# A change to a kernel

A Trainium2 kernel in raw Bass. Each change is traced through the code before it is run; then its result is given, and at the end why.

## The inputs

From the reference program:

~~~python
D_MODEL = 2048
BATCH = 1
SEQ = 256
DEPTH = 2
CHUNK = 64
N_MIXERS = 2
POOL_WINDOWS = (2, 4, 8, 16)
N_POOL_GROUPS = len(POOL_WINDOWS)
POOL_GROUP_DIM = D_MODEL // N_POOL_GROUPS
HGRN_EXPAND = 128
HGRN_HEADS = D_MODEL // HGRN_EXPAND
HGRN_DK = HGRN_EXPAND
HGRN_DV = D_MODEL // HGRN_HEADS
D_FF = -(-8 * D_MODEL // (3 * 256)) * 256
N_MOD = 6
EPS = 1e-6
kernel_name = 'hybrid_pool_hgrn2_adaln_trunk'
_drawn_inputs = setup_inputs
def setup_inputs(seed: int = 0) -> dict:
    key = jax.random.key(seed)
    ks = jax.random.split(key, 16)
    n_pool = (DEPTH + 1) // 2
    n_hgrn = DEPTH // 2
    D, G = D_MODEL, POOL_GROUP_DIM
    nrm = jax.random.normal
    f32 = jnp.float32
    return {
        'x': nrm(ks[0], (BATCH, SEQ, D), f32),
        'c': nrm(ks[1], (BATCH, D), f32),
        'norm_mix_gain': 1.0 + 0.02 * nrm(ks[2], (DEPTH, D), f32),
        'norm_ffn_gain': 1.0 + 0.02 * nrm(ks[3], (DEPTH, D), f32),
        'w_ada': 0.5 * D ** -0.5 * nrm(ks[4], (DEPTH, D, N_MOD * D), f32),
        'b_ada': 0.02 * nrm(ks[5], (DEPTH, N_MOD * D), f32),
        'pool_w': G ** -0.5 * nrm(ks[6], (n_pool, N_POOL_GROUPS, G, G), f32),
        'pool_scale': 1.0 + 0.02 * nrm(ks[7], (n_pool, D), f32),
        'hgrn_w_in': D ** -0.5 * nrm(ks[8], (n_hgrn, D, 4 * D), f32),
        'hgrn_w_out': D ** -0.5 * nrm(ks[9], (n_hgrn, D, D), f32),
        'hgrn_norm_gain': 1.0 + 0.02 * nrm(ks[10], (n_hgrn, D), f32),
        'hgrn_lb': 1.0 + 0.1 * nrm(ks[11], (DEPTH, D), f32),
        'w_ffn_in': D ** -0.5 * nrm(ks[12], (DEPTH, D, 2 * D_FF), f32),
        'w_ffn_out': D_FF ** -0.5 * nrm(ks[13], (DEPTH, D_FF, D), f32),
        'final_gain': 1.0 + 0.02 * nrm(ks[14], (D,), f32),
    }
def setup_inputs(seed=0):
    import zlib
    import numpy as np
    out = dict(_drawn_inputs(seed))
    spreads = {}
    factors = {'norm_mix_gain': 5.737,
     'norm_ffn_gain': 6.68,
     'pool_scale': 8.0,
     'hgrn_norm_gain': 8.0,
     'hgrn_lb': 3.54,
     'final_gain': 2.781}
    for name, (base, spread) in spreads.items():
        noise = np.random.default_rng([zlib.crc32(name.encode()), seed]).standard_normal(out[name].shape)
        drawn = base * np.exp(spread * noise) if base else spread * noise
        out[name] = __import__('jax').numpy.asarray(drawn.astype(out[name].dtype))
    for name, factor in factors.items():
        out[name] = (out[name] * factor).astype(out[name].dtype)
    return out
~~~

## The kernel

This version passes the check below. Parts that the changes do not touch are left out, as marked.

~~~python
from contextlib import ExitStack
import numpy as np
import concourse.bass as bass
from concourse import mybir
F32 = mybir.dt.float32
F32R = mybir.dt.float32r
BF16 = mybir.dt.bfloat16
ALU = mybir.AluOpType
ACT = mybir.ActivationFunctionType
AXX = mybir.AxisListType.X
P = 128
CH = 512
EPS = 1e-6
WINDOWS = (2, 4, 8, 16)
# ... lines 15 to 24 left out
def due(step, n, first, last):
    return [k for k in range(n) if first + k * (last - first + 1) // n == step]
def build(nc, x, c, norm_mix_gain, norm_ffn_gain, w_ada, b_ada, pool_w, pool_scale, hgrn_w_in,
          hgrn_w_out, hgrn_norm_gain, hgrn_lb, w_ffn_in, w_ffn_out, final_gain, out):
    D = x.shape[2]
    TB = x.shape[1] // P
    S = TB * P
    KD = D // P
    NCH = D // CH
# ... lines 34 to 36 left out
    HG = CH // P
    HALF = KD // 2
    NL = 3 + len(LEVELS)
    UW = 2 * CH
    UB = UW // P
# ... lines 42 to 48 stand in the diff
    TURN = 5
    HID = TURN + 8
    UPD = 16
    SUM = 3
    LA, LD = 7, 5
# ... lines 54 to 69 left out
    FFN_IN = [HALF] * (4 * NA) + [KD] * (2 * (NF - NA))
    STEPS = [HG] * NCH + FFN_IN + [KF] * NCH + [KD] * (5 * NCH) + FFN_IN + [KF] * NCH
    START = [sum(STEPS[:n]) for n in range(len(STEPS) + 1)]
    def pairs_through(chunk):
        return (START[chunk + 1] + (WFIRST if chunk == C_WOUT else 0)) // 2
    A0, H0, W0, A1, OUT1 = (START[n] for n in (C_A0, C_H, C_WOUT, C_A1, C_OUT1))
# ... lines 76 to 82 stand in the diff
              ((1, SC_M, 1), OUT0 + 14, OUT0 + 68, None), ((0, G_F, 1), OUT0 + 76, OUT0 + 132, OUT0 + 144),
              ((1, SH_F, 0), H0 + 24, H0 + 72, None), ((1, SC_F, 0), H0 + 82, H0 + 130, None),
              ((1, G_M, 0), H0 + 140, H0 + 188, None), ((1, G_M, 1), H0 + 200, H0 + 248, W0 + 47),
              ((1, SH_F, 1), A1 + 2, A1 + 50, None), ((1, SC_F, 1), A1 + 56, A1 + 106, A1 + 116),
              ((1, G_F, 0), OUT1 - 116, OUT1 - 60, None), ((1, G_F, 1), OUT1 + 46, OUT1 + 84, OUT1 + 110)]
    UNITS = HEAD + [b[0] for b in BEHIND]
    SPAN = {len(HEAD) + n: b[1:3] for n, b in enumerate(BEHIND)}
    TAKE = {len(HEAD) + n: b[3] or b[2] + SUM + 8 for n, b in enumerate(BEHIND)}
    UNIT = {u: n for n, u in enumerate(UNITS)}
# ... lines 92 to 98 stand in the diff
    def is_gate(u):
        return UNITS[u][1] in (G_M, G_F)
    ctx = ExitStack()
    with ctx:
        def sb(name, shape, dt=F32, where=ctx):
            return where.enter_context(nc.sbuf_tensor(name, shape, dt))
        def sem(name):
            return ctx.enter_context(nc.semaphore(name))
        ones = sb("ones", [P, P])
        cols = sb("cols", [P, P])
        cond = sb("cond", [P, KD])
        mod = sb("mod", [P, 2, 2 * KD])
        gain = sb("gain", [P, KD])
        zero = sb("zero", [P, KD])
# ... lines 113 to 118 left out
        bias = sb("bias", [97, CH])
        FILL = 192
        sb("fill", [P, FILL], mybir.dt.uint8)
        xs = sb("xs", [P, TB, D])
# ... lines 123 to 127 left out
        ada = sb("ada", [P, ADA, UW])
        acc = sb("acc", [P, UW])
        feat = sb("feat", [P, 2, 2, S])
        gate = sb("gate", [P, 2, CH])
# ... lines 132 to 138 stand in the diff
            edge = sb("edge", [P, HG, PAD], where=pooling)
            inv = sb("inv", [P, PAD], where=pooling)
            lbt = sb("lbt", [P, 4, KD], where=pooling)
            rows = sb("rows", [P, P], where=pooling)
            ada_head = sb("ada_head", [P, ADA_HEAD - ADA, UW], where=pooling)
        with ExitStack() as partial:
            part_gate = sb("part_gate", [P, NF, TB, CH], where=partial)
            part_value = sb("part_value", [P, NA, TB, CH], where=partial)
        with ExitStack() as hgrn:
            fT = sb("fT", [P, HG, S], where=hgrn)
            kT = sb("kT", [P, HG, S], where=hgrn)
            bT = sb("bT", [P, HG, S], where=hgrn)
            qT = sb("qT", [P, HG, S], where=hgrn)
            dec = sb("dec", [P, 2, HG, S], where=hgrn)
            kdec = sb("kdec", [P, 2, HG, S], where=hgrn)
            qdec = sb("qdec", [P, 2, HG, P], where=hgrn)
            sdiag = sb("sdiag", [P, HG, TB, P], where=hgrn)
            scross = sb("scross", [P, HG, P], where=hgrn)
            smask = sb("smask", [P, HG * TB, P // 2], where=hgrn)
            vt = sb("vt", [P, TB, CH], where=hgrn)
            sg = sb("sg", [P, TB, CH], where=hgrn)
            og = sb("og", [P, TB, D], where=hgrn)
            keep = sb("keep", [P, HG * S], BF16, where=hgrn)
            masks = sb("masks", [P, len(LEVELS), P // 2], where=hgrn)
        g_hi = sb("g_hi", [P, KF, S], F32R)
        g_lo = sb("g_lo", [P, KF, S], F32R)
        ident = sb("ident", [P, P])
        junk = sb("junk", [P, CH], BF16)
        def bank_use(half, i, what, j=0):
            order = ["f", "q", "s"] + [("l", k) for k in range(NL - 2) if k % 2 == half]
            if i == NCH - 1:
                order = ["f", "q", "s"]
                steps = [(at, ("l", k)) for k, at in enumerate(LEVEL[i]) if k % 2 == half]
                steps += [(at, ("t", k)) for k, at in enumerate(TURN_OUT)]
                order += [x for _, x in sorted(steps)]
            order += ["o", ("t", NCH - 1)]
            return USES_BEFORE[half] + i * (4 + (NL - 2) // 2) + order.index((what, j) if what in "lt" else what) + 1
# ... lines 176 to 180 left out
        small = [ctx.enter_context(nc.psum_tensor(f"small{i}", [P, CH], F32)) for i in range(2)]
        modp = ctx.enter_context(nc.psum_tensor("modp", [P, 2, CH], F32))
        C_GMIX, C_GFFN, C_HGAIN, C_LB = KD, 3 * KD, 5 * KD, 6 * KD
        raw_loaded = [sem(f"raw_loaded{i}") for i in range(RAW)]
        ada_loaded = [sem(f"ada_loaded{i}") for i in range(ADA_HEAD)]
        ada_free = [sem(f"ada_free{i}") for i in range(ADA_HEAD)]
        params_loaded = sem("params_loaded")
        x_loaded = sem("x_loaded")
# ... lines 189 to 194 stand in the diff
        hgrn_consts = sem("hgrn_consts")
        w_used = sem("w_used")
        unit_reduced = sem("unit_reduced")
        small_full = [sem(f"small_full{i}") for i in range(2)]
        hi_ready = sem("hi_ready")
        unit_taken = sem("unit_taken")
# ... lines 201 to 212 left out
        unit_summed = sem("unit_summed")
# ... lines 214 to 243 left out
        def ada_buffer(slot):
            return ada[:, slot] if slot < ADA else ada_head[:, slot - ADA]
        def ada_arrived(eng, n):
            slot, before = ada_slot(n)
            eng.wait_ge(ada_loaded[slot], 16 * (before + 1))
        def ada_used(eng, n):
            slot, before = ada_slot(n)
            eng.wait_ge(ada_free[slot], before + 1)
        def unit_buffer(u):
            return feat_acc if u < len(HEAD) and u % 2 else acc[:, :]
        def buffer_uses(u):
            return u - 1 if u < len(HEAD) else max(u, len(HEAD) - 1) if u > len(HEAD) else len(HEAD) - 1
        block = ctx.enter_context(nc.Block())
        @block.sync
        def _(sp):
            t = Tally()
            def load_w(src):
                n = t.get("raw")
                slot = n % RAW
                if n >= RAW:
                    sp.wait_ge(lo_ready, n - RAW + 1)
                sp.dma_start(raw[:, slot], src.rearrange("(a p) n -> p a n", p=P)).then_inc(raw_loaded[slot], 16)
                t.tick("raw")
            def load_ada():
# ... lines 268 to 280 stand in the diff
                sp.dma_start(ada_buffer(slot), w_ada[layer, k * P:(k + 1) * P, at:at + UW]).then_inc(ada_loaded[slot], 16)
                t.tick("ada")
            def load_unit(first=0, last=KD):
                for _ in range(first, last):
                    load_ada()
            def load_chunk(src, at, first, n, loaded=0):
                for s in range(n):
                    if s % 2 == 0 and s >= loaded:
                        k = first + s
                        load_w(src[k * P:(k + 2) * P, at:at + CH])
                    for span in SPAN.values():
                        for _ in due(t.get("step"), KD, *span):
                            load_ada()
                    t.tick("step")
            at = 0
            for src in (c, norm_mix_gain, norm_ffn_gain, hgrn_norm_gain, hgrn_lb):
# ... lines 297 to 310 stand in the diff
            sp.dma_start(pscale[:, :, :].rearrange("p a n -> p (a n)"),
                         pool_scale[0:1, :].to_broadcast([P, D])).then_inc(pscale_loaded, 16)
            load_unit()
            load_unit()
            load_unit(0, 10)
            for s in range(0, AHEAD, 2):
                load_w(w_ffn_in[0, s * P:(s + 2) * P, 0:CH])
            load_unit(10, KD)
            def load_ffn_in(layer):
                for part in range(2):
                    for j in range(NA):
                        for o in range(2):
                            load_chunk(w_ffn_in[layer], o * F + j * CH, part * HALF, HALF, 0 if layer or part or j or o else AHEAD)
                for j in range(NA, NF):
                    for o in range(2):
                        load_chunk(w_ffn_in[layer], o * F + j * CH, 0, KD)
# ... lines 327 to 329 left out
            load_chunk(hgrn_w_in[0], D, 0, KD)
            load_chunk(hgrn_w_in[0], 0, 0, KD)
            for i in range(NCH):
                load_chunk(hgrn_w_in[0], i * CH + 2 * D, 0, KD)
                load_chunk(hgrn_w_in[0], i * CH + 3 * D, 0, KD)
                if i + 1 < NCH:
                    load_chunk(hgrn_w_in[0], i * CH + (D + CH), 0, KD)
                    load_chunk(hgrn_w_in[0], i * CH + CH, 0, KD)
            for first, n in ((0, WFIRST), (WFIRST, HG)):
                for half in range(2):
                    load_chunk(hgrn_w_out[0], half * CH, first, n)
# ... lines 341 to 345 left out
            assert t.get("ada") == KD * len(UNITS)
            for slot in range(2):
                ada_used(sp, t.get("ada") - ADA + slot)
            sp.dma_start(fgain, final_gain.rearrange("(a n) -> a n", a=1).to_broadcast([P, D])).then_inc(fgain_loaded, 16)
            for tb in range(TB):
                sp.wait_ge(y_ready, tb + 1)
                sp.dma_start(out[0, tb * P:(tb + 1) * P, :], xs[:, tb]).then_inc(stored, 16)
            sp.wait_ge(stored, 16 * TB)
# ... lines 354 to 356 left out
        def _(pool):
            pool.memset(ident[:, :], 0.0).then_inc(consts, 1)
            pool.memset(ones[:, :], 1.0).then_inc(consts, 1)
            pool.memset(zero[:, :], 0.0).then_inc(consts, 1)
# ... lines 361 to 364 left out
            pool.affine_select(out=ident[:, :], in_=ident[:, :], compare_op=ALU.not_equal, fill=1.0,
# ... lines 366 to 372 left out
            for j, h in enumerate(LEVELS):
# ... lines 374 to 377 left out
            for j, h in enumerate(LEVELS):
# ... lines 379 to 382 left out
        def _(pe):
# ... lines 384 to 390 left out
            def segment(chunk, hi, lo, first, n, after=None, before=None, begin=True, end=True):
# ... lines 392 to 394 left out
                for s in range(n):
                    if before is not None:
                        before(s)
                    g, k = t.get("step"), first + s
                    slot = g // 2 % SPL
                    wh, wl = w_hi[:, slot, g % 2], w_lo[:, slot, g % 2]
                    if g % 2 == 0:
                        pe.wait_ge(lo_ready, g // 2 + 1)
                    for tb in range(TB):
                        ts = slice(tb * P, (tb + 1) * P)
                        o = prod[par][:, tb]
                        pe.matmul(o, hi[:, k, ts], wh, start=(begin and s == 0), stop=False)
                        pe.matmul(o, hi[:, k, ts], wl, start=False, stop=False)
                        mm = pe.matmul(o, lo[:, k, ts], wh, start=False, stop=(end and s == n - 1))
                    if g % 2:
                        mm.then_inc(w_used, 1)
# ... lines 411 to 413 left out
                    for u, (_, last) in SPAN.items():
                        if g == last + SUM:
                            reduce_unit(u)
            def product(hi, lo, first=0, after=None, before=None):
                chunk = t.get("chunk")
                segment(chunk, hi, lo, first, STEPS[chunk], after, before)
                t.tick("chunk")
            def h_product(after=None, before=None, first=0):
# ... lines 422 to 462 stand in the diff
                    mm = pe.matmul(modp[:, o], ones[:, :], a[:, o * CH:(o + 1) * CH], start=not begun, stop=True)
                mm.then_inc(unit_reduced, 1)
            def turn(block_of):
                for half in range(2):
                    bank(half)
                    for j in range(2):
                        for tb in range(TB):
                            o = (j * TB + tb) * P
                            mm = pe.transpose(small[half][:, o:o + P], block_of(tb, 2 * half + j), ident[:, :])
                    filled(mm, half)
            def turn_tok():
                turn(lambda tb, b: tok[:, tb, b * P:(b + 1) * P])
            def turn_normalised():
                t.tick("tok")
                pe.wait_ge(tok_ready, t.get("tok"))
                turn_tok()
# ... lines 479 to 481 left out
            def features(k):
                if k == 0:
                    turn_normalised()
                if k % HG == 0 and k // HG + 1 < NCH:
                    turn_normalised()
                if k % 2 == 0:
                    t.tick("h")
                    pe.wait_ge(h_ready, t.get("h"))
            pe.wait_ge(consts, N_CONSTS)
# ... lines 491 to 520 stand in the diff
                        turn_normalised()
                        if layer:
                            turn_normalised()
                    if s % 2 == 0:
                        t.tick("h")
                        pe.wait_ge(h_ready, t.get("h"))
                def second_features(_):
                    if t.get("step") - 1 in (FEATURES_B[layer] + 2, FEATURES_B[layer] + 10):
                        turn_normalised()
# ... lines 530 to 535 left out
                for j in range(NF):
                    def turn_before(s):
                        if s == TURN:
                            if j <= NA:
                                pe.wait_ge(hidden_ready, layer * NA + j)
                                turn_tok()
                            else:
                                turn_hidden(C_B[layer] + 2 * j - 1)
                    h_product(turn_before if j else None, None if j else second_half, HALF if j < NA else 0)
                    h_product(None, None, HALF if j < NA else 0)
# ... lines 546 to 559 left out
            def turn_heads(i, what, block_of, j=0):
                for half in range(2):
                    use = bank_use(half, i, what, j)
                    bank_of(half, use)
                    for b in range(2):
                        for tb in range(TB):
                            o = (b * TB + tb) * P
                            mm = pe.transpose(small[half][:, o:o + P], block_of(tb, 2 * half + b), ident[:, :])
                    mm.then_inc(small_full[half], 1)
            def self_scores(i, k):
# ... lines 570 to 573 left out
                for hd in (2 * k, 2 * k + 1):
                    for blk in range(TB):
                        o = ((hd % 2) * TB + blk) * P
                        ts = slice(blk * P, (blk + 1) * P)
                        mm = pe.matmul(small[k][:, o:o + P], kT[:, hd, ts], qT[:, hd, ts], start=True, stop=True)
                mm.then_inc(small_full[k], 1)
            def level_scores(i, j):
# ... lines 581 to 583 left out
                for hd in range(HG):
                    if j == 0:
                        mm = pe.matmul(small[b][:, hd * P:(hd + 1) * P], kdec[:, b, hd, 0:P], qdec[:, b, hd, :],
                                       start=True, stop=True)
                        continue
                    for blk in range(TB):
                        o = (hd * TB + blk) * H
                        mm = pe.matmul(small[b][:, o:o + H], kdec[:, b, hd, blk * P:(blk + 1) * P],
                                       qdec[:, b, hd, blk * H:(blk + 1) * H], start=True, stop=True)
                mm.then_inc(small_full[b], 1)
            def output(i):
                pe.wait_ge(s_ready, i + 1)
                evacuated(pe, C_H + 4 * i + 2)
                for tb in range(TB):
                    bank_of(tb, bank_use(tb, i, "o"))
                    for hd in range(HG):
# ... lines 600 to 602 left out
                        mm = pe.matmul(small[tb][:, hs], sdiag[:, hd, tb], vt[:, tb, hs], start=(tb == 0), stop=True)
                    mm.then_inc(small_full[tb], 1)
# ... lines 605 to 646 left out
        def _(act):
            t = Tally()
            def hi():
                n = t.get("pair")
                r, slot = n % RAW, n % SPL
                act.wait_ge(raw_loaded[r], 16 * (n // RAW + 1))
                if n >= SPL:
                    act.wait_ge(w_used, n - SPL + 1)
                act.activation(w_hi[:, slot], raw[:, r], ACT.Copy).then_inc(hi_ready, 1)
                t.tick("pair")
# ... lines 657 to 659 left out
            def chunk(before=None, done=0):
                for k in range(STEPS[t.get("chunk")]):
                    for u, at in TAKE.items():
                        if t.get("step") == at:
                            take_unit(u)
                    if before is not None:
                        before(k)
                    if k >= done and k % 2 == 0:
                        hi()
                    t.tick("step")
                t.tick("chunk")
            def take_unit(u):
                layer, section, half = UNITS[u]
                act.wait_ge(unit_reduced, u + 1)
                if is_gate(u):
                    earlier = sum(is_gate(v) for v in range(u))
                    if earlier:
                        act.wait_ge(x_updated, 2 * earlier)
                    act.activation(gate[:, :, :], modp[:, :, :], ACT.Copy).then_inc(unit_taken, 1)
                    return
                at = (KD if section in (SC_M, SC_F) else 0) + half * UB
                act.activation(mod[:, 0 if section < SH_F else 1, at:at + UB], modp[:, 0, 0:UB], ACT.Copy).then_inc(unit_taken, 1)
# ... lines 682 to 692 left out
            def sqrt_table():
                if t.get("table"):
                    act.wait_ge(table_ready, t.get("table"))
                act.activation(spare[:, :], zero[:, 0:1], ACT.Sqrt).then_inc(table_ready, 1)
# ... lines 697 to 704 left out
            def modulate(gains, shifts, n, into=None):
                for half in range(2):
# ... lines 707 to 709 left out
                    for j in range(2):
                        k = n * HG + 2 * half + j
                        dst = feat[:, half, j] if into is None else into[:, 2 * half + j, PAD:]
                        ins = act.activation(dst, small[half][:, j * S:(j + 1) * S], ACT.Identity,
                                             bias=shifts[:, k:k + 1], scale=gains[:, k:k + 1])
# ... lines 715 to 725 left out
                act.activation(dst, prod[chunk_at % 2][:, :, :], func).then_inc(prod_free[chunk_at % 2], 1)
            act.wait_ge(cols_ready, 1)
            act.activation(cond[:, :], cols[:, 0:KD], ACT.Silu).then_inc(cond_ready, 1)
            act.wait_ge(lb_max, 3)
# ... lines 730 to 736 stand in the diff
            take_unit(0)
            act.wait_ge(x_loaded, 16 * TB)
            for n in range(NCH):
                square(n)
# ... lines 741 to 756 stand in the diff
            for _ in range(HG):
                hi()
            square_updated(0)
            square_updated(1)
            take_unit(5)
# ... lines 762 to 765 left out
            take_unit(6)
# ... lines 767 to 769 left out
            take_unit(7)
# ... lines 771 to 774 left out
            def ffn_in(layer):
                base_a, base_b, second = C_A[layer], C_B[layer], FEATURES_B[layer]
                shifts = mod[:, 1, 0:KD]
                def part_of(chunk_at):
                    j, o = (chunk_at - base_a) // 2, chunk_at % 2
                    return (part_value if o else part_gate)[:, j]
                for c2 in range(2 * NA):
# ... lines 782 to 787 stand in the diff
                            act.wait_ge(gain_ready, 7 if layer else 4)
                            modulate(gain, shifts, 2)
                        if t.get("step") == second + 16:
                            modulate(gain, shifts, 3)
# ... lines 792 to 794 left out
                for j in range(NF):
# ... lines 796 to 798 left out
                    def in_value(k):
                        if j and k in (HID - HALF, HID - HALF + 1):
                            take_hidden(j - 1, k - HID + HALF)
# ... lines 802 to 809 left out
            def ffn_out(layer):
# ... lines 811 to 817 left out
                if layer == 0:
# ... lines 819 to 835 left out
            def modulate_output(n):
                for half in range(2):
                    act.wait_ge(small_full[half], bank_use(half, NCH - 1, "t", n))
                    act.wait_ge(h_ready, t.get("h") - 1)
                    for j in range(2):
                        k = n * HG + 2 * half + j
                        ins = act.activation(feat[:, half, j], small[half][:, j * S:(j + 1) * S], ACT.Identity,
                                             bias=zero[:, k:k + 1], scale=cols[:, C_HGAIN + k:C_HGAIN + k + 1])
                    ins.then_inc(small_free[half], 1)
                    t.tick("h")
            def recurrence(_):
                for i in range(NCH):
# ... lines 848 to 864 left out
                    if i == NCH - 1 and at - 1 - LA in TURN_OUT:
                        modulate_output(TURN_OUT.index(at - 1 - LA))
# ... lines 867 to 879 left out
            for _ in range(4 * NCH - 1):
                chunk(recurrence)
            def in_wout(k):
                recurrence(k)
                for n, at in enumerate(WUPDATE):
# ... lines 885 to 897 left out
        def _(dve):
            t = Tally()
            def lo():
                n = t.get("pair")
                r, slot = n % RAW, n % SPL
                dve.wait_ge(hi_ready, n + 1)
                dve.tensor_tensor(w_lo[:, slot], raw[:, r], w_hi[:, slot], ALU.subtract).then_inc(lo_ready, 1)
                t.tick("pair")
            def ahead():
                for _ in range(AHEAD // 2):
                    lo()
            def chunk(after=None, done=0, before=None):
                for k in range(STEPS[t.get("chunk")]):
                    if before is not None:
                        before(k)
                    if k >= done and k % 2 == 0:
                        lo()
                    if after is not None:
                        after(k)
                    for span in SPAN.values():
                        for _ in due(t.get("step"), KD, *span):
                            fold()
                    t.tick("step")
                t.tick("chunk")
            def fold():
                u = t.get("unit")
                first, last = folded(u)
                k = first + t.get("folds")
                n = u * KD + k
                slot, _ = ada_slot(n)
                a = unit_buffer(u)
# ... lines 929 to 934 stand in the diff
                    ada_used(dve, n - 1)
                    ins = dve.scalar_tensor_tensor(a, ada_buffer(slot), cond[:, k:k + 1], a, ALU.mult, ALU.add)
# ... lines 937 to 948 stand in the diff
                for _ in range(n):
                    fold()
            def norm_root():
                dve.wait_ge(squared, t.get("sq"))
                dve.tensor_reduce(rstd[:, :], ssq[:, :, :], AXX, ALU.add).then_inc(var_step, 1)
                t.tick("var")
                dve.wait_ge(var_step, t.get("var"))
                dve.tensor_scalar(rstd[:, :], rstd[:, :], 1.0 / D, EPS, ALU.mult, ALU.add).then_inc(var_step, 1)
# ... lines 957 to 960 left out
            def gains_of(gains, branch, first, n, unit):
                dve.wait_ge(unit_taken, unit + 1)
                dve.scalar_tensor_tensor(gain[:, first:first + n], mod[:, branch, KD + first:KD + first + n], 1.0,
                                         cols[:, gains + first:gains + first + n], ALU.add, ALU.mult).then_inc(gain_ready, 1)
            def norm_prepare(gains, branch, unit):
                gains_of(gains, branch, 0, KD, unit)
                norm_root()
            def normalise(n, turned=0):
                if n == 0:
                    dve.wait_ge(rstd_ready, t.get("norm"))
                if t.get("small1") + turned:
                    dve.wait_ge(small_full[1], t.get("small1") + turned)
                if t.get("upd"):
                    dve.wait_ge(x_updated, t.get("upd"))
                for tb in range(TB):
                    ins = dve.tensor_scalar(tok[:, tb], xs[:, tb, n * CH:(n + 1) * CH], rstd[:, tb:tb + 1], None, ALU.mult)
                ins.then_inc(tok_ready, 1)
# ... lines 978 to 987 left out
            def features(k):
                if k == 0:
                    normalise(0)
                    for n in range(2):
                        normalise(n + 1, 1)
                        split_feat(n)
                if k % HG == 0 and k // HG >= 2:
                    if k // HG + 1 < NCH:
                        normalise(k // HG + 1, 1)
                    split_feat(k // HG)
            def update(chunk_at, at, gates, unit):
                par = chunk_at % 2
                multiplied(dve, chunk_at)
                dve.wait_ge(unit_taken, unit + 1)
# ... lines 1002 to 1008 left out
                dve.tensor_tensor(xc, xc, tok[:, :, :], ALU.add).then_inc(x_updated, 1)
# ... lines 1010 to 1022 left out
            dve.tensor_tensor(lbt[:, 0], lbt[:, 2], lbt[:, 3], ALU.add).then_inc(lb_ready, 1)
# ... lines 1024 to 1029 left out
            dve.tensor_tensor(lbt[:, 0], lbt[:, 2], lbt[:, 3], ALU.add).then_inc(lb_ready, 1)
# ... lines 1031 to 1033 left out
            dve.tensor_scalar(upper[:, :], lower[:, :], -1.0, 1.0, ALU.mult, ALU.add).then_inc(lb_ready, 1)
            dve.wait_ge(cond_ready, 1)
            t.tick("sq", NCH * TB)
            def pool_group(n, w, between):
                src, span, lo_end = padded, 1, 1
                def done(ins):
                    ins.then_inc(pool_step, 1)
                    t.tick("pool")
                    between()
                    dve.wait_ge(pool_step, t.get("pool"))
                t.tick("small0")
                t.tick("small1")
                dve.wait_ge(small_free[0], t.get("small0"))
                dve.wait_ge(small_free[1], t.get("small1"))
                while span < w:
                    dst = win[0] if src is not win[0] else win[1]
                    done(dve.tensor_tensor(dst[:, :, lo_end:], src[:, :, lo_end:],
                                           src[:, :, lo_end - span:PAD + S - span], ALU.add))
                    src, span = dst, 2 * span
                    lo_end += span
                h = padded[:, :, PAD:]
                done(dve.scalar_tensor_tensor(diff[:, :, :], src[:, :, PAD:], 1.0 / w, h, ALU.mult, ALU.subtract))
                done(dve.tensor_tensor(edge[:, :, 0:w], src[:, :, PAD:PAD + w],
                                       inv[:, 0:w].unsqueeze(1).to_broadcast([P, HG, w]), ALU.mult))
                done(dve.tensor_tensor(diff[:, :, 0:w], edge[:, :, 0:w], h[:, :, 0:w], ALU.subtract))
                split_h(diff[:, :, :], n * HG, HG).then_inc(h_ready, 2)
            def pool_update(n):
                dve.wait_ge(pscale_loaded, 16)
                dve.wait_ge(unit_taken, 5 + n // 2)
                dve.tensor_tensor(pscale[:, n], pscale[:, n], gate[:, n % 2], ALU.mult).then_inc(pscale_ready, 1)
                dve.wait_ge(pscale_ready, n + 1)
# ... lines 1065 to 1115 stand in the diff
                dve.tensor_tensor(tok[:, :, :], tok[:, :, :], prod[1][:, :, :], ALU.mult).then_inc(prod_free[1], 1)
            def low_hidden(j, half):
                t.tick(f"small{half}")
                t.tick("hid")
# ... lines 1120 to 1123 left out
            def ffn_in(layer):
                base_b, second = C_B[layer], FEATURES_B[layer]
                def in_a(_):
                    g = t.get("step")
                    if g == second:
                        gains_of(C_GFFN + layer * KD, 1, HALF, HALF, UNIT[(layer, SC_F, 1)])
                        normalise(2)
                    if g == second + 8:
                        normalise(3, 1)
# ... lines 1133 to 1135 left out
                def first_half(k):
                    if k == 0:
                        if layer:
                            normalise(0)
                        normalise(1, 1)
# ... lines 1141 to 1144 left out
                def add_gate(j):
# ... lines 1146 to 1148 left out
                    dve.tensor_tensor(tok[:, :, :], prod[0][:, :, :], part_gate[:, j], ALU.add).then_inc(prod_free[0], 1)
                def add_value(j):
                    multiplied(dve, base_b + 2 * j + 1)
                    pv = part_value[:, j]
                    dve.tensor_tensor(pv, prod[1][:, :, :], pv, ALU.add).then_inc(prod_free[1], 1)
                    dve.wait_ge(silu_ready, layer * NA + j + 1)
                    evacuated(dve, base_b + 2 * j + 1)
                    dve.tensor_tensor(tok[:, :, :], tok[:, :, :], pv, ALU.mult).then_inc(hidden_ready, 1)
                for j in range(NF):
# ... lines 1158 to 1163 left out
                    def in_value(k):
                        if j < NA and k == LD - 1:
                            add_gate(j)
                        if j and k in (HID - HALF, HID - HALF + 1):
                            low_hidden(j - 1, k - HID + HALF)
# ... lines 1169 to 1171 left out
            def ffn_out(layer):
                base = C_OUT1 if layer else C_OUT0
                for n in range(NCH):
                    def in_out(k):
                        if n == 0 and k == LD - 1:
                            take_value(C_B[layer], NF - 1)
                        if n == 0 and k in (HID, HID + 1):
                            low_hidden(NF - 1, k - HID)
                        if n and k == UPD:
                            update(base + n - 1, n - 1, gate[:, (n - 1) % 2], UNIT[(layer, G_F, (n - 1) // 2)])
                    chunk(in_out)
                if layer == 0:
                    ahead()
                update(base + NCH - 1, NCH - 1, gate[:, 1], UNIT[(layer, G_F, 1)])
# ... lines 1186 to 1198 left out
            def cumulate(i):
                dve.wait_ge(log_ready, i + 1)
                dve.tensor_tensor_scan(bT[:, :, :].rearrange("p a s -> p (a s)"), keep[:, :],
                                       dec[:, 1].rearrange("p a s -> p (a s)"), 0.0, ALU.mult, ALU.add).then_inc(b_ready, 1)
# ... lines 1203 to 1229 left out
            def self_scores(i, k):
                dve.wait_ge(small_full[k], bank_use(k, i, "s"))
                dve.tensor_tensor(sdiag[:, 2 * k:2 * k + 2].rearrange("p a b s -> p (a b) s"),
                                  small[k][:, :].rearrange("p (n s) -> p n s", s=P),
                                  ident[:, :].unsqueeze(1).to_broadcast([P, 2 * TB, P]), ALU.mult).then_inc(small_free[k], 1)
            def level_scores(i, j):
# ... lines 1236 to 1252 left out
                dve.tensor_tensor(target, target, smask[:, :, :].rearrange("p n s -> p (n s)").rearrange("p (n h) -> p n h", h=h),
                                  ALU.add).then_inc(s_ready if j == NL - 3 else s_masked, 1)
            def output_norm(i):
                dve.wait_ge(osq_ready, TB * (i + 1))
                dve.tensor_reduce(hn[:, :, :].rearrange("p a b -> p (a b)"),
                                  sq.rearrange("p a (b s) -> p (a b) s", s=P), AXX, ALU.add).then_inc(ovar_step, 1)
                dve.wait_ge(ovar_step, 2 * i + 1)
                dve.tensor_scalar(hn[:, :, :], hn[:, :, :], 1.0 / P, EPS, ALU.mult, ALU.add).then_inc(ovar_step, 1)
# ... lines 1261 to 1344 left out
~~~

## The check

Each version is built for the chip and then run in the instruction-level simulator with its race detector on. The run must end, and the outputs must be finite and agree with the reference within bounds. A version can fail by a data race, a semaphore race, a deadlock, NaN or inf, wrong values, a read of memory that it has not written, or a refusal by the build. The simulator fills memory that was never written with NaN and refuses most reads of bytes that still belong to an earlier tile.

## Change 1, to the kernel above

~~~diff
--- before.py
+++ after.py
@@ -42,7 +42,7 @@
     RAW = 4
     SPL = 4
     ADA, ADA_HEAD = 4, 16
-    PE_FOLDS, PE_COLUMNS = 8, 4
+    PE_GATE, PE_ROWS = 10, 7
     AHEAD = 4
     NA = 9
     EVAC = 7
@@ -76,7 +76,7 @@
     OUT0 = START[C_OUT0]
     FEATURES_B = (A0 + 118, A1 + 118)
     SH_M, SC_M, G_M, SH_F, SC_F, G_F = range(6)
-    HEAD = [(0, SH_M, 0), (0, SC_M, 0), (0, SH_M, 1), (0, SC_M, 1), (0, G_M, 0), (0, G_M, 1), (0, SH_F, 0), (0, SC_F, 0)]
+    HEAD = [(0, SC_M, 0), (0, SH_M, 0), (0, SC_M, 1), (0, SH_M, 1), (0, G_M, 0), (0, G_M, 1), (0, SC_F, 0), (0, SH_F, 0)]
     BEHIND = [((0, SH_F, 1), A0 + 2, A0 + 50, None), ((0, SC_F, 1), A0 + 56, A0 + 106, A0 + 116),
               ((0, G_F, 0), A0 + 118, A0 + 172, None), ((1, SH_M, 0), A0 + 180, A0 + 234, None),
               ((1, SH_M, 1), A0 + 242, A0 + 296, None), ((1, SC_M, 0), A0 + 304, OUT0 + 6, None),
@@ -92,7 +92,16 @@
     def folded(u):
         if u >= len(HEAD):
             return 0, KD
-        return (PE_FOLDS, KD) if is_gate(u) else (0, KD - PE_COLUMNS)
+        return PE_GATE if is_gate(u) else PE_ROWS, KD
+    def in_columns(u):
+        return u < len(HEAD) and not is_gate(u)
+    def columns_before(u):
+        return sum(in_columns(v) for v in range(u))
+    def rows_before(u):
+        return u - columns_before(u)
+    def bias_column(u):
+        _, section, half = UNITS[u]
+        return (SH_M, SC_M, SH_F, SC_F).index(section) * KD + half * UB
     def ada_slot(n):
         head = len(HEAD) * KD
         return (n % ADA_HEAD, n // ADA_HEAD) if n < head else (n % ADA, head // ADA_HEAD + (n - head) // ADA)
@@ -132,7 +141,8 @@
         tok = sb("tok", [P, TB, CH])
         with ExitStack() as pooling:
             pscale = sb("pscale", [P, NCH, CH], where=pooling)
-            cond_rows = sb("cond_rows", [P, PE_FOLDS, P], where=pooling)
+            cond_rows = sb("cond_rows", [P, PE_GATE, P], where=pooling)
+            brows = sb("brows", [4 * KD, P], where=pooling)
             padded = sb("padded", [P, HG, PAD + S], where=pooling)
             win = [sb(f"win{i}", [P, HG, PAD + S], where=pooling) for i in range(2)]
             diff = sb("diff", [P, HG, S], where=pooling)
@@ -189,6 +199,8 @@
         bias_loaded = [sem(f"bias_loaded{i}") for i in range(2)]
         pscale_loaded = sem("pscale_loaded")
         rows_ready = sem("rows_ready")
+        brows_loaded = sem("brows_loaded")
+        row_added = sem("row_added")
         fgain_loaded = sem("fgain_loaded")
         stored = sem("stored")
         consts = sem("consts")
@@ -268,13 +280,14 @@
                 u, k = t.get("ada") // KD, t.get("ada") % KD
                 layer, section, half = UNITS[u]
                 at = section * D + half * UW
-                if k == ADA:
-                    if u > 1:
-                        sp.wait_ge(unit_summed, 2 * (u - 1))
+                if k == ADA and not in_columns(u):
+                    n = rows_before(u)
+                    if n > 1:
+                        sp.wait_ge(unit_summed, 2 * (n - 1))
                     for r in range(2):
-                        row = 64 * (u % 2) + 32 * r
+                        row = 64 * (n % 2) + 32 * r
                         sp.dma_start(bias[row:row + 1, :],
-                                     b_ada[layer:layer + 1, at + r * CH:at + (r + 1) * CH]).then_inc(bias_loaded[u % 2], 16)
+                                     b_ada[layer:layer + 1, at + r * CH:at + (r + 1) * CH]).then_inc(bias_loaded[n % 2], 16)
                 slot, before = ada_slot(t.get("ada"))
                 if before:
                     sp.wait_ge(ada_free[slot], before)
@@ -297,14 +310,18 @@
                 n = src.shape[0] * KD
                 sp.dma_start(rows[at:at + n, :], src.rearrange("l (k p) -> (l k) p", p=P)).then_inc(params_loaded, 16)
                 at += n
-            load_unit()
+            load_unit(0, ADA)
+            for n, section in enumerate((SH_M, SH_F)):
+                sp.dma_start(brows[2 * n * KD:2 * (n + 1) * KD, :],
+                             b_ada[0, section * D:(section + 2) * D].rearrange("(k p) -> k p", p=P)).then_inc(brows_loaded, 16)
+            load_unit(ADA, KD)
             for tb in range(TB):
                 sp.dma_start(xs[:, tb], x[0, tb * P:(tb + 1) * P, :]).then_inc(x_loaded, 16)
             load_unit()
             load_unit()
             load_chunk(pool_w[0, 0], 0, 0, HG)
+            load_unit()
             load_chunk(pool_w[0, 1], 0, 0, HG)
-            load_unit()
             load_unit()
             load_chunk(pool_w[0, 2], 0, 0, HG)
             load_chunk(pool_w[0, 3], 0, 0, HG)
@@ -422,41 +439,33 @@
                 product(h_hi, h_lo, first, after, before)
             def multiply_loads(u):
                 pe.wait_ge(unit_taken, u)
-                for k in range(PE_FOLDS):
+                n_rows, _ = folded(u)
+                for k in range(n_rows):
                     n = u * KD + k
                     slot, _ = ada_slot(n)
                     ada_arrived(pe, n)
                     for o in range(2):
-                        mm = pe.matmul(modp[:, o], cond_rows[:, k], ada_buffer(slot)[:, o * CH:(o + 1) * CH], start=(k == 0), stop=False)
-                    mm.then_inc(ada_free[slot], 1)
-            def multiply_columns(u, last):
-                for k in range(KD - PE_COLUMNS, KD):
-                    n = u * KD + k
-                    slot, _ = ada_slot(n)
-                    ada_arrived(pe, n)
-                    for j in range(UB):
-                        mm = pe.matmul(modp[:, 0, j:j + 1], ada_buffer(slot)[:, j * P:(j + 1) * P], cond[:, k:k + 1], start=False,
-                                       stop=(last and k == KD - 1 and j == UB - 1))
+                        mm = pe.matmul(modp[:, o], cond_rows[:, k], ada_buffer(slot)[:, o * CH:(o + 1) * CH], start=(k == 0),
+                                       stop=(in_columns(u) and k == n_rows - 1))
                     mm.then_inc(ada_free[slot], 1)
             def sum_columns(u, first, last):
-                pe.wait_ge(unit_summed, 2 * (u + 1))
                 a = unit_buffer(u)
                 for j in range(UB):
                     mm = pe.matmul(modp[:, 0, j:j + 1], a[:, j * P:(j + 1) * P], ones[:, 0:1], start=first, stop=(first or (last and j == UB - 1)))
                 mm.then_inc(unit_reduced, 1)
-            def head_unit(u):
-                if u:
-                    pe.wait_ge(unit_taken, u)
-                pe.matmul(modp[:, 0, 0:UB], ones[:, :], zero[:, 0:UB], start=True, stop=False)
-                multiply_columns(u, False)
+            def head_columns(u):
+                pe.wait_ge(row_added, columns_before(u) + 1)
+                b = bias_column(u)
+                pe.matmul(modp[:, 0, 0:UB], brows[:, :], ident[0:4 * KD, b:b + UB], start=True, stop=False)
+                ada_used(pe, u * KD + KD - 1)
                 sum_columns(u, False, True)
             def reduce_unit(u):
+                pe.wait_ge(unit_summed, 2 * (rows_before(u) + 1))
                 if not is_gate(u):
                     pe.wait_ge(unit_taken, u)
                     sum_columns(u, True, True)
                     return
                 a, begun = unit_buffer(u), u < len(HEAD)
-                pe.wait_ge(unit_summed, 2 * (u + 1))
                 if not begun:
                     pe.wait_ge(unit_taken, u)
                 for o in range(2):
@@ -491,30 +500,37 @@
             pe.wait_ge(params_loaded, 16 * 5)
             filled(pe.transpose(small[0][:, 0:P], rows[:, :], ident[:, :]), 0)
             pe.wait_ge(cond_ready, 1)
-            head_unit(0)
-            turn_normalised()
-            head_unit(1)
-            turn_normalised()
-            head_unit(2)
-            turn_normalised()
-            head_unit(3)
-            turn_normalised()
             pe.wait_ge(rows_ready, 1)
+            pe.wait_ge(brows_loaded, 16 * 2)
             def pool_product(n):
                 t.tick("h", 2)
                 pe.wait_ge(h_ready, t.get("h"))
                 h_product(first=n * HG)
+            multiply_loads(0)
+            head_columns(0)
+            multiply_loads(1)
+            turn_normalised()
+            head_columns(1)
+            multiply_loads(2)
+            turn_normalised()
+            head_columns(2)
+            multiply_loads(3)
+            turn_normalised()
+            pool_product(0)
+            head_columns(3)
             multiply_loads(4)
-            pool_product(0)
+            turn_normalised()
             pool_product(1)
             reduce_unit(4)
             multiply_loads(5)
             pool_product(2)
             pool_product(3)
             reduce_unit(5)
+            multiply_loads(6)
             turn_normalised()
-            head_unit(6)
-            head_unit(7)
+            head_columns(6)
+            multiply_loads(7)
+            head_columns(7)
             def ffn_in(layer):
                 def first_half(s):
                     if s == 0:
@@ -730,7 +746,7 @@
             act.activation(lbt[:, 2:4], lbt[:, 2:4], ACT.Exp).then_inc(lb_exp, 1)
             act.wait_ge(consts, N_CONSTS)
             act.wait_ge(cond_ready, 1)
-            for k in range(PE_FOLDS):
+            for k in range(PE_GATE):
                 rows_k = act.activation(cond_rows[:, k], ones[:, :], ACT.Identity, bias=zero[:, 0:1], scale=cond[:, k:k + 1])
             rows_k.then_inc(rows_ready, 1)
             t.tick("small0")
@@ -741,16 +757,20 @@
             root()
             take_unit(1)
             act.wait_ge(gain_ready, 1)
+            act.wait_ge(unit_taken, 2)
             modulate(gain, mod[:, 0, 0:KD], 0, padded)
-            take_unit(2)
             act.wait_ge(h_ready, 2)
             modulate(gain, mod[:, 0, 0:KD], 1, padded)
-            for _ in range(HG):
-                hi()
+            take_unit(2)
+            hi()
+            hi()
             take_unit(3)
             act.wait_ge(gain_ready, 2)
+            act.wait_ge(unit_taken, 4)
             act.wait_ge(h_ready, 4)
             modulate(gain, mod[:, 0, 0:KD], 2, padded)
+            hi()
+            hi()
             act.wait_ge(h_ready, 6)
             modulate(gain, mod[:, 0, 0:KD], 3, padded)
             take_unit(4)
@@ -782,6 +802,7 @@
                     def in_a(k):
                         if c2 == 0 and k == 0:
                             act.wait_ge(gain_ready, 6 if layer else 3)
+                            act.wait_ge(unit_taken, UNIT[(layer, SH_F, 0)] + 1)
                             modulate(gain, shifts, 0)
                             modulate(gain, shifts, 1)
                         if t.get("step") == second + 8:
@@ -929,6 +950,12 @@
                 if k == first and buffer_uses(u) > 0:
                     dve.wait_ge(unit_reduced, buffer_uses(u))
                 ada_arrived(dve, n)
+                if in_columns(u) and k == last - 1:
+                    ada_used(dve, n - 1)
+                    ada_used(dve, u * KD + first - 1)
+                    row = a[0:1, :].rearrange("p (a n) -> p a n", a=2)
+                    dve.tensor_tensor(row, row, modp[0:1, :, :], ALU.add).then_inc(row_added, 1)
+                    dve.wait_ge(row_added, columns_before(u) + 1)
                 if k == first:
                     ins = dve.tensor_scalar(a, ada_buffer(slot), cond[:, k:k + 1], None, ALU.mult)
                 else:
@@ -937,12 +964,14 @@
                 ins.then_inc(ada_free[slot], 1)
                 t.tick("folds")
                 if k == last - 1:
-                    ada_used(dve, n)
-                    dve.wait_ge(bias_loaded[u % 2], 32 * (u // 2 + 1))
-                    for r in range(2):
-                        row = 64 * (u % 2) + 32 * r
-                        b = a[row:row + 1, r * CH:(r + 1) * CH]
-                        dve.tensor_tensor(b, b, bias[row:row + 1, :], ALU.add).then_inc(unit_summed, 1)
+                    if not in_columns(u):
+                        ada_used(dve, n)
+                        at = rows_before(u)
+                        dve.wait_ge(bias_loaded[at % 2], 32 * (at // 2 + 1))
+                        for r in range(2):
+                            row = 64 * (at % 2) + 32 * r
+                            b = a[row:row + 1, r * CH:(r + 1) * CH]
+                            dve.tensor_tensor(b, b, bias[row:row + 1, :], ALU.add).then_inc(unit_summed, 1)
                     t.tick("unit")
                     t.n["folds"] = 0
             def folds(n):
@@ -1065,51 +1094,51 @@
                 update(n, n, pscale[:, n], 4 + n // 2)
             def nothing():
                 pass
-            folds(KD - PE_COLUMNS)
-            folds(6)
+            folds(KD - PE_ROWS)
+            folds(1)
             norm_root()
-            folds(3)
+            gains_of(C_GMIX, 0, 0, HALF, 0)
+            folds(2)
             normalise(0)
-            folds(3)
+            folds(4)
+            normalise(1, 1)
+            folds(2)
             dve.wait_ge(consts, N_CONSTS)
-            folds(3)
-            gains_of(C_GMIX, 0, 0, HALF, 1)
-            normalise(1, 1)
-            folds(1)
             pool_group(0, WINDOWS[0], fold)
+            normalise(2, 1)
+            folds(5)
+            gains_of(C_GMIX, 0, HALF, HALF, 2)
+            pool_group(1, WINDOWS[1], nothing)
+            lo()
+            lo()
+            folds(5)
+            normalise(3, 1)
             folds(4)
-            folds(2)
-            normalise(2, 1)
-            folds(1)
-            pool_group(1, WINDOWS[1], fold)
-            folds(4)
-            gains_of(C_GMIX, 0, HALF, HALF, 3)
-            normalise(3, 1)
-            for _ in range(HG):
-                lo()
             pool_group(2, WINDOWS[2], nothing)
-            pool_group(3, WINDOWS[3], fold)
-            folds(KD - PE_FOLDS - 7)
+            lo()
+            lo()
+            folds(KD - PE_GATE)
+            pool_group(3, WINDOWS[3], nothing)
             pool_update(0)
             pool_update(1)
             for _ in range(HG):
                 lo()
-            folds(KD - PE_FOLDS)
-            folds(3)
+            folds(KD - PE_GATE)
+            folds(2)
             pool_update(2)
             folds(2)
             pool_update(3)
             folds(2)
             norm_root()
+            folds(1)
+            normalise(0)
             folds(2)
-            normalise(0)
-            folds(3)
-            folds(9)
+            gains_of(C_GFFN, 1, 0, HALF, 6)
             t.tick("step", HG * NCH)
             t.tick("chunk", NCH)
+            folds(5)
             ahead()
-            folds(3)
-            gains_of(C_GFFN, 1, 0, HALF, 7)
+            folds(4)
             def take_value(base, j):
                 multiplied(dve, base + 2 * j + 1)
                 evacuated(dve, base + 2 * j)
~~~

### Trace

1. The diff, hunk by hunk.
   - Constants: `PE_GATE, PE_ROWS = 10, 7` replace 8 and 4.
   - `HEAD`: scale units now precede shift units. `folded`, `in_columns`, `columns_before`, `rows_before` and `bias_column` are changed or new.
   - SBUF: `cond_rows` grows to 10 rows; new `brows` [64, 128].
   - Semaphores: `brows_loaded`, `row_added`.
   - SP: bias rows only for non-column units; two `brows` DMAs; unit 3 moves between pool weight chunks 0 and 1.
   - PE: `multiply_loads` serves every head unit; `head_columns` replaces `head_unit`; `reduce_unit` takes the `unit_summed` wait; the start-up order changes.
   - ACT: `unit_taken` self-waits, `hi()` split 2+2, `take_unit(2)` later.
   - DVE: `fold` adds a PSUM row, and the start-up schedule is rewritten.

2. Space. `pooling` gains 2·512 B in `cond_rows` and 512 B in `brows`. With D_FF = 5632, `NF` = 11, the alternative `partial` scope holds 11·2·512·4 + 9·2·512·4 = 81920 B. The printed pooling tensors, with a PAD of 16 as the widest window suggests, come to 8192+5120+512+4352+8704+4096+256+64+256+512+49152 = 81216 B. Pooling stays below `partial`, so the peak does not grow on that figure; the value of PAD itself is left out.

3. Does `brows` hold the right rows? Section 0 loads b_ada 0..2D into rows 0..31 (SH_M, SC_M); section 3 loads 3D..5D into rows 32..63 (SH_F, SC_F). `bias_column` uses the same order: unit 0 (SC_M, half 0) gives 16, unit 7 (SH_F, half 0) gives 32. `pe.matmul(modp[:, 0, 0:UB], brows[:, :], ident[0:4 * KD, b:b + UB]...)` contracts 64 partitions and gives out[p, j] = brows[b+j, p], the needed column bias. PE waits `brows_loaded` 32, two DMAs of 16, and `consts`. All 64 rows are written.

4. Is the row sum right? `multiply_loads(0)` runs k = 0..6 with `start=(k == 0)` in each of modp's two banks and stops at k = 6. Every output partition holds the same partial row. DVE folds k = 7..15 and adds `modp[0:1]` once, to row 0 of the buffer; the later contraction with `ones` counts it once. Operands: 1 SBUF and 1 PSUM, fp32 output in SBUF, within the Trainium skill's limit of one PSUM tensor input for VectorE (PSUM page).

5. Can DVE read modp while PE writes it? At k = 15 it waits `ada_used(dve, u*KD+6)`: slot 6, value u+1, incremented by the last matmul of k = 6. PE's next modp write is in `head_columns`, after `row_added >= columns_before(u)+1`; for u = 6 that is 5. ACT's read of the preceding unit is closed by `pe.wait_ge(unit_taken, u)` in `multiply_loads`. No bank conflict.

6. Is the buffer row itself ordered? Fold 14 is awaited by `ada_used(dve, n - 1)`, the add by `row_added`, and only then fold 15. PE waits `ada_used(pe, u*KD+15)`, slot 15 at u+1, before `sum_columns(u, False, True)`. The start matmul set the bits of columns 0..7, so the sums accumulate. The `unit_summed` wait removed from `sum_columns` is present in `reduce_unit` and replaced here.

7. Bias count. `rows_before`: u=4 →0, 5 →1, 8 →2, 9 →3. DVE increments 2 per row unit; `reduce_unit(4)` waits 2, `reduce_unit(8)` waits 6. SP for n = 2 waits 2, meaning unit 4's rows were consumed before partitions 0 and 32 are rewritten. DVE waits `bias_loaded[at % 2]` 32·(at//2+1). Consistent.

8. Fold totals: column units 9, gates 6. DVE runs 9 (u0); 1+2+4+2 = 9 (u1); four inside `pool_group(0)` plus 5 (u2); 5+4 (u3); 6 (u4); 6 (u5); 2+2+2+1+2 = 9 (u6); 5+4 (u7). `lo` runs 2+2+4 = 8 pairs for four pool chunks; `hi` matches with 2+2+4, the last HG lying in context.

9. Start-up deadlock? u0's fold 15 needs `multiply_loads(0)`, which needs `rows_ready`; ACT writes `cond_rows` before `take_unit(0)`, so it closes. `gains_of(...0)` waits `unit_taken` 1. `normalise(0)` waits ACT's root, which precedes `take_unit(1)`. `normalise(1, 1)` waits turn 1, which sits before `head_columns(1)`. Unit 1 then ends, ACT takes it and modulates group 0 with gain 1 and `unit_taken` 2.

10. Middle. `normalise(2, 1)` needs turn 2, after `multiply_loads(2)` with `unit_taken` 2: available. `gains_of(...2)` needs `unit_taken` 3; ACT first modulates group 1 (h_ready 2 from `pool_group(0)`, turn 2 done), then takes unit 2. `normalise(3, 1)` needs turn 3, after `multiply_loads(3)` with `unit_taken` 3. `pool_group(2)` needs modulate 2, hence `take_unit(3)`, hence `head_columns(3)` behind `pool_product(0)`. That product needs lo pairs 0, 1, already issued, whose hi ACT runs before `take_unit(3)`. Its raw data comes before unit 3 on SP. Closed.

11. Later. `pool_group(3)` needs turn 4, after `multiply_loads(4)`; unit 4 loads ask only for unit 3's frees. `pool_update(0)` waits `pscale`, behind chunks 2 and 3 needing `lo_ready` 4: done. `reduce_unit(4)` follows `pool_product(1)`, whose pairs 2, 3 are done. Unit 6's folds 7, 8 need slots freed by `multiply_loads(5)`, after `reduce_unit(4)`. Both hold.

12. End of the head. `normalise(0)` precedes unit 6's completion. The ACT lines around `take_unit(6)` are left out, but unchanged. The old DVE had 9 of 12 folds of unit 6 before its `normalise(0)` and 9 of 12 of unit 7 before `ahead()`. ACT's root and ahead conversions therefore could not wait for those units to end, and the new order keeps both relations. Unit 7's folds 7..11 include two loads behind the ahead weights, whose `lo_ready` 5 and 6 are met by the four-pair block.

13. Scale and shift use. Gains read units 0, 2, 6; shifts come from units 1, 3, 7. ACT waits `unit_taken` 2, 4 and `UNIT[...]+1` = 8 before reading them as bias, so its own writes have finished. `gain_ready` reaches 1, 2, 3 as awaited. Rewriting `gain[:, 0:8]` waits `unit_taken` 7, later on ACT's strict FIFO queue than the pool modulations.

14. Overlay. `brows`, `cond_rows` and `ada_head` share space with `partial`, written only from FFN products, which PE issues after `head_columns(7)`. `feat_acc` for unit 7 is read before `unit_reduced` 8, which `take_unit(7)` awaits ahead of `modulate` into `feat`.

15. Weighing. No fault was found. The riskiest new access is DVE's read of `modp[0:1, :, :]` between two PE uses; `ada_used(dve, u * KD + first - 1)` and PE's `row_added` wait close it. The remaining doubt lies in left-out ACT lines. The forecast is that the run ends with correct values.

Verdict before the run: it passes the check (chance of passing: 87 in 100).

### Result

The version passed the check. It also gave the right result on a Trainium2 chip.

## Why change 1 passed

A near version failed with a data race:

~~~text
RaceCondition: Single-core race (core 0)
READ(mod) without proper synchronization with prior op WRITE(mod) which is Activation instruction #23, but this READ is only synchronized with Activation instructions through #22.
Prior Instruction I-12913 : ACT Activation wait:S[unit_reduced]>=2 out=[dt.float32@mod_set:[[64, 128], [1, 8]]] in=[dt.float32@modp_set:[[1024, 128], [1, 8]], 0, 1, 0] func=ActivationFunctionType.Copy  update:S[unit_taken]++1
[cut]
~~~

From that version to this one:

~~~diff
--- before.py
+++ after.py
@@ -758,4 +758,5 @@
             take_unit(1)
             act.wait_ge(gain_ready, 1)
+            act.wait_ge(unit_taken, 2)
             modulate(gain, mod[:, 0, 0:KD], 0, padded)
             act.wait_ge(h_ready, 2)
@@ -766,4 +767,5 @@
             take_unit(3)
             act.wait_ge(gain_ready, 2)
+            act.wait_ge(unit_taken, 4)
             act.wait_ge(h_ready, 4)
             modulate(gain, mod[:, 0, 0:KD], 2, padded)
@@ -801,4 +803,5 @@
                         if c2 == 0 and k == 0:
                             act.wait_ge(gain_ready, 6 if layer else 3)
+                            act.wait_ge(unit_taken, UNIT[(layer, SH_F, 0)] + 1)
                             modulate(gain, shifts, 0)
                             modulate(gain, shifts, 1)
~~~

The change could most easily have broken where ScalarE reads shifts that it wrote itself. `HEAD` now puts each scale unit before its shift unit, so `gains_of(C_GMIX, 0, 0, HALF, 0)` waits only for `unit_taken` 1. The old call waited for unit 1, the scale, and so also covered the earlier shift, unit 0. That cover, carried by `gain_ready`, is gone.

`act.wait_ge(unit_taken, 2)` restores it before `modulate(gain, mod[:, 0, 0:KD], 0, padded)`. The waits for 4 and for `UNIT[(layer, SH_F, 0)] + 1` do the same for units 3 and 7.

The near version lacks exactly these three waits. Its message names the write I-12913, a Copy from `modp` to 8 columns of `mod` after `unit_reduced` >= 2, which is `take_unit(1)`. The unsynchronised read is cut off; it is likely the first `modulate`, through `bias=shifts[:, k:k + 1]`.

The deciding rule, read from the message and the three added waits together, since the reader's line is cut off: for the race detector, queue order on ScalarE does not order a read after that engine's own write. The Trainium skill's Vector engine page agrees for a like case on trn2, a ScalarE accumulator output read stale as the next op's `scale`. The near version on a chip is not run.

The trace in hindsight. The forecast was right. Step 13 decided it: it names the `unit_taken` waits of 2, 4 and 8 and says what they close. Step 15 ranks the `modp` row read as riskiest, while the near version's race was on `mod`; the reasoning of step 5 for that row read still holds.

Recounted: 81216 and 81920 B, 9 and 6 folds per unit, 8 pairs, `unit_summed` 2 and 6, `row_added` 5.

Step 12 leaned on left-out ScalarE lines, and step 2 assumed a PAD of 16. The pass settles both doubts for this version: the build found space and the head ended.

To carry over. When a change reorders producers, check whether a wait on a later one had also covered an earlier one; a ScalarE bias that ScalarE itself wrote needs a wait that covers that write, directly or through another engine, or an explicit drain, despite the shared queue.
